# A change to a kernel

A Trainium2 kernel in raw Bass. Each change is traced through the code before it is run; then its result is given, and at the end why.

## The inputs

From the reference program:

~~~python
D_MODEL = 1024
BATCH = 1
SEQ = 256
DEPTH = 2
CHUNK = 128
N_SGU_GROUPS = 8
SGU_WIDTH = D_MODEL
SGU_GROUP = SGU_WIDTH // N_SGU_GROUPS
DIFF_HEAD_DIM = 64
N_DIFF_HEADS = D_MODEL // (2 * DIFF_HEAD_DIM)
DIFF_QK_WIDTH = N_DIFF_HEADS * 2 * DIFF_HEAD_DIM
DIFF_V_WIDTH = N_DIFF_HEADS * 2 * DIFF_HEAD_DIM
Q_BLOCK = 128
ROPE_THETA = 10000.0
N_BRANCH = 2
IN_WIDTH = 2 * SGU_WIDTH + 2 * DIFF_QK_WIDTH + DIFF_V_WIDTH + N_BRANCH * D_MODEL
SPLITS = [SGU_WIDTH, 2 * SGU_WIDTH, 2 * SGU_WIDTH + DIFF_QK_WIDTH,
          2 * SGU_WIDTH + 2 * DIFF_QK_WIDTH,
          2 * SGU_WIDTH + 2 * DIFF_QK_WIDTH + DIFF_V_WIDTH]
D_FF = 2816
ALPHA = (2.0 * DEPTH) ** 0.25
BETA = (8.0 * DEPTH) ** -0.25
LN_EPS = 1e-5
CHUNK_2 = 64
HEAD_DIM = 64
NORM_EPS = 1e-6
D_RWKV = D_MODEL // 2
N_RWKV_HEADS = D_RWKV // HEAD_DIM
D_CONV = D_MODEL // 2
CONV_WIDTH = 31
LORA_DECAY = 64
LORA_ICLR = 64
LORA_GATE = 128
GN_EPS = 1e-5 * HEAD_DIM
CONV_LN_EPS = 1e-5
N_C_LAYERS = DEPTH // 2
def setup_inputs(seed=0):
    out = dict(first_inputs(seed))
    for name, value in second_inputs(seed + 1).items():
        if name != "x":
            out[name + "_2"] = value
    return out
def setup_inputs(seed=0):
    import zlib
    import numpy as np
    out = dict(_drawn_inputs(seed))
    spreads = {}
    factors = {'gate_b': 8.0,
     'sgu_ln_g': 8.0,
     'sgu_ln_b': 8.0,
     'sgu_b': 8.0,
     'diff_ln_g': 8.0,
     'a_lnx_g_2': 4.812,
     'a_lnx_b_2': 3.525,
     'b_ln_g_2': 3.396,
     'b_ln_b_2': 3.613,
     'c_q_norm_g_2': 7.673,
     'c_k_norm_g_2': 8.0}
    for name, (base, spread) in spreads.items():
        noise = np.random.default_rng([zlib.crc32(name.encode()), seed]).standard_normal(out[name].shape)
        drawn = base * np.exp(spread * noise) if base else spread * noise
        out[name] = __import__('jax').numpy.asarray(drawn.astype(out[name].dtype))
    for name, factor in factors.items():
        out[name] = (out[name] * factor).astype(out[name].dtype)
    return out
~~~

## The kernel

This version passes the check below. Parts that the changes do not touch are left out, as marked.

~~~python
import math
from contextlib import ExitStack
import numpy as np
import concourse.bass as bass
import concourse.mybir as mybir
P = 128
T = 256
TB = T // P
D = 1024
KT = D // P
FF = 2816
STEP = 256
STEPS = FF // STEP
BODIES = (STEPS - 3) // 4
# ... lines 15 to 17 left out
UNIT = 2048
# ... lines 19 to 23 left out
HD = 64
# ... lines 25 to 39 left out
class Counts:
    def __init__(self, engine, held):
        self.engine, self.held = engine, held
# ... lines 43 to 45 left out
    def count(self, name, k=1):
        self.seen[name] = self.seen.get(name, 0) + k
    def next(self, name, k=1):
        self.count(name, k)
        return self.so_far(name)
    def hold(self):
        self.engine.sem_inc(self.held, 1)
USED = ("x", "w_in", "gate_b", "sgu_ln_g", "sgu_ln_b", "sgu_w", "sgu_b", "lam", "diff_ln_g", "w_branch", "w_out",
        "ffn_w1", "ffn_w3", "ffn_w2", "ln_g", "ln_b",
        "norm_gains_2", "ffn_w_gate_2", "ffn_w_up_2", "ffn_w_down_2", "a_w_in_2", "a_shift_mu_2",
# ... lines 56 to 58 left out
def program(nc, a, out):
# ... lines 60 to 71 left out
    wf = [sb(f"wf{s}", [P, UNIT])[:, :] for s in range(4)]
# ... lines 73 to 84 left out
    hid = sb("hid", [P, TB, STEP])
    sil = sb("sil", [P, TB, STEP])
# ... lines 87 to 89 left out
    scale = mhalf[:, P:P + 1]
# ... lines 91 to 94 left out
    ssq = sb("ssq", [P, 4])
# ... lines 96 to 109 left out
    for s, (f_at, h_at, l_at) in enumerate(((4096, 6144, 8192), (0, 10240, 12288)), 4):
        wf.append(part(f_at, UNIT))
# ... lines 112 to 125 left out
    rope2 = sil[:, :, :].rearrange("p b n -> p (b n)")
    qh, kh = ([t[:, w, :] for t in (hid, sil)] for w in range(2))
# ... lines 128 to 149 left out
    sumA = wf[5].rearrange("p (j k t) -> p j k t", j=4, k=4)
    sumA_h, sumA_l = (t[5].rearrange("p (j k t) -> p j k t", j=4, k=4) for t in (wh, wl))
    SUM1, SUM2, SUM3, SUM4 = range(4)
    bankX, bankY, bankZ = (bank[i][:, :] for i in (4, 5, 7))
# ... lines 154 to 160 stand in the diff
    new("tr", "xt_hi", "xt_ready", "x_ready", "gen0", "gen1")
    new("var", "rstd", "gains_ld", "dve", "act", "pool")
    new("sgu_ld", "v_ready", "sgw_tr", "sgw_ready", "sgu_mm", "ha_ready")
    new("rope", "rope_tr", "qk_ready")
    new("s_ready0", "s_ready1", "smax", "e_ready", "a_ready", "a_tr", "aT_ready", "o_ready", "o_out")
    new("o_sq", "hb_ready", "gate_on", "m_ready", "small_in", "small_out", "squared", "out_st")
    new("sq", "x_new", "done", "head_var", "head_rstd", "c_ld", "sel_ready", "cumT_ready", "eT1_tr", "eT1_ready")
    new("mu_ld", "ab_ld", "late_ld", "q_ready", "prev0_ld", "prev1_ld", "lmix", "lora_ready", "lora_tr", "loraT_ready", "ups_mm", "za_ready")
    new("sag_ready", "g_ready", "cum_mm", "exp_ready", "tot_mm", "tot_ready", "kk_ready", "k_new", "ab_ready", "rk_ready")
# ... lines 170 to 176 stand in the diff
    def bcast_row(ap, n):
        return bass.AP(tensor=ap.tensor, offset=ap.offset, ap=[[0, P], [1, n]])
    kq, kp = part(0, TB, RW), part(1024, TB, RW)
# ... lines 180 to 213 left out
    gate_up = sil[:, :, :].rearrange("p b n -> p (b n)")
# ... lines 215 to 226 left out
    N_t, D_t, DT_t, Z_t = ([wf[s][:, g * HALF:(g + 1) * HALF].rearrange("p (a t) -> p a t", a=4) for g in range(4)]
# ... lines 228 to 265 left out
    def _(sp):
        c = Counts(sp, SEM["held"])
        def load(s, *pieces, to=None):
            sp.wait_ge(SEM[f"lo{s}"], c.so_far(f"lo{s}"))
            c.count(f"lo{s}")
            for dst, src in pieces:
                sp.dma_start(dst, src).then_inc(SEM[to or f"ld{s}"], 16)
        def rows(w):
            return w.rearrange("(k p) n -> p k n", p=P)
        def up_unit(w1, w3, j, s, h, to=None):
            dst = wf[s].rearrange("p (k n) -> p k n", k=4)
            load(s, *((dst[:, :, m * STEP:(m + 1) * STEP],
                       rows(w)[:, 4 * h:4 * h + 4, ds(j * STEP, STEP)]) for m, w in enumerate((w1, w3))), to=to)
        def up(w1, w3, j, s):
            for h in range(2):
                up_unit(w1, w3, j, s + h, h)
        def down(w2, j, s=2):
            load(s, (wf[s].rearrange("p (k n) -> p k n", k=2), rows(w2[ds(j * STEP, STEP), :])))
        def half_panel(w, col, s, h):
            load(s, (wf[s].rearrange("p (k n) -> p k n", k=4), rows(w)[:, 4 * h:4 * h + 4, ds(col, HALF)]))
# ... lines 286 to 288 left out
        def ffn(w1, w3, w2, led=False, next_led=False, first=False):
            if not led:
                up(w1, w3, 0, 4)
            if not next_led:
                up(w1, w3, 1, 0)
            down(w2, 0)
# ... lines 295 to 297 left out
            for i in range(BODIES):
                ja, jb, jc, jd = range(2 + 4 * i, 6 + 4 * i)
                if i == 0:
                    up_unit(w1, w3, ja, 3, 0)
                    up_unit(w1, w3, ja, 4, 1)
                    down(w2, 1)
                up_unit(w1, w3, jb, 3, 0)
                up_unit(w1, w3, jb, 1, 1)
                down(w2, ja, 0)
                up_unit(w1, w3, jc, 4, 0)
                up_unit(w1, w3, jd, 1, 0, "b12_ld")
# ... lines 309 to 320 stand in the diff
            for dst, src in ((mhalf[:, :], a["c_mhalf"]), (cs, a["c_rope"]), (tri, a["c_tri"]), (laminit, a["c_laminit"]),
                             (negm_f, a["c_negm"]), (identb_f, a["c_identb"])):
                sp.dma_start(dst, src).then_inc(SEM["const_ld"], 16)
        sp.dma_start(ident[:, :], a["c_ident"]).then_inc(SEM["start_ld"], 16)
        sp.dma_start(x[:, :, :], a["x"][0].rearrange("(b p) n -> p b n", p=P)).then_inc(SEM["start_ld"], 16)
        for n in STARTED:
            sp.sem_inc(SEM[n], 1)
        for l in range(DEPTH):
            w1, w3, w2 = (a[n][l] for n in ("ffn_w1", "ffn_w3", "ffn_w2"))
            w_in, w_br, w_out = (a[n][l] for n in ("w_in", "w_branch", "w_out"))
            ffn(w1[0], w3[0], w2[0], first=l == 0)
            for n, pair in enumerate((2, 0, 1, 0, 1, 0, 1, 0, 1, 0, 1, 0, 1)):
# ... lines 333 to 338 left out
            sp.wait_ge(SEM["hb_ready"], c.next("hb_ready", TB))
            up_unit(w1[1], w3[1], 0, 4, 0)
            for p in range(2):
                panel(w_out, p * HALF, p)
            up_unit(w1[1], w3[1], 0, 5, 1)
            ffn(w1[1], w3[1], w2[1], True)
        w1, w3, w2 = a["ffn_w_gate_2"], a["ffn_w_up_2"], a["ffn_w_down_2"]
        ffn(w1[0, 0], w3[0, 0], w2[0, 0])
# ... lines 347 to 350 left out
        load(0, (wf[0].rearrange("p (k n) -> p k n", k=KT), rows(wa)[:, :, 2560:2816]))
# ... lines 352 to 360 left out
        sp.wait_ge(SEM["dt_mm"], c.next("dt_mm", 24))
        up(w1[0, 1], w3[0, 1], 1, 0)
        sp.wait_ge(SEM["y_mm"], c.next("y_mm", TB))
        up(w1[0, 1], w3[0, 1], 0, 4)
        ffn(w1[0, 1], w3[0, 1], w2[0, 1], led=True, next_led=True)
        ffn(w1[1, 0], w3[1, 0], w2[1, 0])
# ... lines 367 to 370 left out
        load(4, (wf[4][:, 0:KT * FOX].rearrange("p (k n) -> p k n", k=KT), rows(wc)[:, :, 4 * D:4 * D + FOX]))
        for col, pair in ((HALF, 0), (D + HALF, 1), (2 * D + HALF, 0), (3 * D, 0), (3 * D + HALF, 1)):
            panel(wc, col, pair)
# ... lines 374 to 379 stand in the diff
            sp.dma_start(out[0].rearrange("(b p) n -> p b n", p=P)[:, b, :], x[:, b, :]).then_inc(SEM["out_st"], 16)
        sp.wait_ge(SEM["out_st"], c.next("out_st", 16 * TB))
    @block.gpsimd
    def _(pool):
        c = Counts(pool, SEM["held"])
        def gains_load(*rows_):
            for i, r in enumerate(rows_):
                pool.dma_start(gains[:, i, :], bcast_row(r, D)).then_inc(SEM["gains_ld"], 16)
        def power(dst, src, n, got, to):
            pool.wait_ge(SEM[got], c.next(got))
            pool.tensor_tensor(dst, src, mhalf[:, 0:n], ALU.pow).then_inc(SEM[to], 1)
        def norm(b):
            power(rstd[:, b:b + 1], ve[:, b:b + 1], 1, "var", "rstd")
        def pre_norm(b):
# ... lines 394 to 407 stand in the diff
            pool.wait_ge(SEM["used5"], c.next("used5", 4))
            for dst, src in ((sgu_gb[:, 0, :], bcast_row(a["sgu_ln_g"][l:l + 1, :], D)),
                             (sgu_gb[:, 1, :], bcast_row(a["sgu_ln_b"][l:l + 1, :], D)),
# ... lines 411 to 419 left out
            layer_norm(l, 1)
            new_x()
            c.count("used5", 3)
# ... lines 423 to 428 stand in the diff
                    pre_norm(b)
# ... lines 430 to 437 stand in the diff
            new_x()
        for p in range(2):
            c.count(f"gen{p}", DIFF_GENS[p] * DEPTH)
            c.count(f"s_ready{p}", DHEADS // 2 * DEPTH)
            c.count("qk_ready", 4 * DEPTH)
        mu = a["a_shift_mu_2"]
# ... lines 444 to 450 stand in the diff
        pool.memset(kp[0:1, 0, :], 0.0).then_inc(SEM["pool"], 1)
        pool.dma_start(k_k, bcast_row(a["a_k_k_2"], RW)).then_inc(SEM["mu_ld"], 16)
        for dst, src in ((lora_up[0:64, :], a["a_decay_up_2"][0]),
# ... lines 454 to 461 left out
        for dst, src in ((gate_up, a["a_gate_up_2"][0]), (k_a, bcast_row(a["a_k_a_2"], RW)),
                         (iclr_base, bcast_row(a["a_iclr_base_2"], RW))):
            pool.dma_start(dst, src).then_inc(SEM["ab_ld"], 16)
        shift(kp, kq, "prev1_ld")
        for dst, src in ((convw_rows[0:31, :], a["b_conv_w_2"][0]), (convw_rows[31:32, :], a["b_conv_b_2"]),
                         (mu_r, bcast_row(mu[0:1, 0:RW], RW))):
# ... lines 468 to 473 left out
        for dst, src in ((r_k, bcast_row(a["a_r_k_2"].rearrange("o h n -> o (h n)"), RW)),
                         (conv_g, bcast_row(a["b_ln_g_2"], RW)), (conv_b, bcast_row(a["b_ln_b_2"], RW)),
                         (lnx_g, bcast_row(a["a_lnx_g_2"], RW)), (lnx_b, bcast_row(a["a_lnx_b_2"], RW))):
# ... lines 477 to 492 left out
        power(h_rstd[:, 0:8], h_sum[:, 0:8], 8, "head_var", "head_rstd")
        for b in range(TB):
            norm(b)
# ... lines 496 to 509 stand in the diff
        pool.wait_ge(SEM["used5"], c.next("used5", 7))
        pool.dma_start(sel[0:SEL, :, :], a["c_sel"]).then_inc(SEM["c_ld"], 16)
        head_norms()
        head_norms()
        pool.wait_ge(SEM["c_ld"], c.next("c_ld", 16 * 7))
        copy(selr, sel[0:SEL, :, :]).then_inc(SEM["sel_ready"], 1)
        head_norms()
# ... lines 517 to 522 stand in the diff
    def _(act):
        c = Counts(act, SEM["held"])
        def prep(s, dmas=1):
            act.wait_ge(SEM[f"ld{s}"], c.next(f"ld{s}", 16 * dmas))
            act.wait_ge(SEM[f"used{s}"], c.so_far(f"used{s}"))
            c.count(f"used{s}")
            act.activation(wh[s], wf[s], ACT.Copy).then_inc(SEM[f"hi{s}"], 1)
        def take_x(b, banks=(6, 7)):
            for r in range(2):
                act.wait_ge(SEM["tr"], c.next("tr"))
                act.activation(xTh[:, 4 * r:4 * r + 4, b * P:(b + 1) * P],
                               bank[banks[r]][:, :].rearrange("p (k t) -> p k t", k=4), ACT.Copy).then_inc(SEM["xt_hi"], 1)
        def cast(s, src):
# ... lines 536 to 541 stand in the diff
        def c_silu(to, src):
            act.activation(to[:, 0:STEP], src[:, 0:STEP], ACT.Silu).then_inc(SEM["h_silu"], 1)
        def silus():
            for b in range(TB):
                silu(b, 4 + b)
        def silu(b, bk):
            act.activation(sil[:, b, :], bank[bk][:, 0:STEP], ACT.Silu).then_inc(SEM["h_silu"], 1)
# ... lines 549 to 551 left out
        def take_hidden(b, i):
            act.wait_ge(SEM["ht_tr"], c.next("ht_tr"))
            act.activation(hTh[i][:, :, b * P:(b + 1) * P],
                           bank[6][:, :].rearrange("p (k t) -> p k t", k=2)[:, :, b * P:(b + 1) * P], ACT.Copy)\
               .then_inc(SEM["ht_hi"], 1)
        def square_sum(b):
# ... lines 558 to 561 left out
            for h in range(2):
                act.activation(y[:, b, h * HALF:(h + 1) * HALF], bank[2 * b + h][:, :], ACT.Square,
                               accum_out=ssq[:, 2 * b + h:2 * b + h + 1]).then_inc(SEM["sq"], 1)
        def new_square_sum(b):
            act.wait_ge(SEM["x_new"], c.next("x_new"))
            act.activation(y[:, b, :], x[:, b, :], ACT.Square, accum_out=ssq[:, 2 * b:2 * b + 1]).then_inc(SEM["sq"], 1)
# ... lines 568 to 588 left out
            prep(2)
        def take_both(i, bk=6):
            act.wait_ge(SEM["ht_tr"], c.next("ht_tr"))
# ... lines 592 to 598 stand in the diff
            c.count("used4")
            half = UNIT // 2
            act.activation(wh[4][:, 0:half], wf[4][:, 0:half], ACT.Copy).then_inc(SEM["first_hi"], 1)
            act.activation(wh[4][:, half:UNIT], wf[4][:, half:UNIT], ACT.Copy).then_inc(SEM["hi4"], 1)
# ... lines 603 to 618 left out
        def ffn(before, after):
# ... lines 620 to 623 left out
            for i in range(BODIES):
                if i == 0:
                    prep(1, 2)
                    prep(3, 2)
                    act.wait_ge(SEM["t_made"], c.next("t_made"))
                    cast(5, wf[5])
# ... lines 630 to 637 left out
                    act.wait_ge(SEM["used1"], c.so_far("used1"))
                    silus()
                    prep(1, 2)
# ... lines 641 to 652 stand in the diff
                act.wait_ge(SEM["c_made"], c.next("c_made"))
                c_silu(C11, C11)
# ... lines 655 to 662 stand in the diff
                c_silu(C22, C22)
                prep(1, 2)
                if i < BODIES - 1:
# ... lines 666 to 668 left out
                if i < BODIES - 1:
# ... lines 670 to 672 left out
                act.wait_ge(SEM["c_made"], c.next("c_made"))
# ... lines 674 to 727 left out
        for l in range(DEPTH):
            ffn(LN if l else None, (1, LN))
            if l == 0:
                act.wait_ge(SEM["const_ld"], c.next("const_ld", 16 * 6))
# ... lines 732 to 743 left out
            def take_panel(n):
                for b in range(TB):
                    act.wait_ge(SEM["rope_tr"], c.next("rope_tr"))
                    act.activation(qkT[:, n // 2, 4 * (n % 2):4 * (n % 2) + 4, b * P:(b + 1) * P],
                                   bank[6 + b][:, :].rearrange("p (h t) -> p h t", h=4), ACT.Copy,
                                   scale=HD ** -0.5 if n < 2 else 1.0).then_inc(SEM["qk_ready"], 1)
# ... lines 750 to 754 left out
            evac(3, 1, lambda b, t: act.activation(val[:, b, 0:HALF], t, ACT.Copy))
            take_panel(3)
            preps(1)
            evac(1, 0, lambda b, t: act.activation(val[:, b, HALF:D], t, ACT.Copy))
# ... lines 759 to 767 left out
            def take_turned():
                act.wait_ge(SEM["a_tr"], c.next("a_tr"))
                act.activation(aT, bank[6][:, 0:384].rearrange("p (k t) -> p k t", k=3), ACT.Copy).then_inc(SEM["aT_ready"], 1)
            def take_output(h):
# ... lines 772 to 777 left out
                act.activation(y[:, :, h * P:(h + 1) * P], bank[7][:, 0:T].rearrange("p (b e) -> p b e", b=TB), ACT.Copy)\
                   .then_inc(SEM["o_out"], 1)
                c.count("o_out")
            for h, s in enumerate((2, 3, 0, 1, 2, 3, 2, 3)):
# ... lines 782 to 812 left out
            ffn(LN, (2, LN) if l < DEPTH - 1 else (2, LN_RMS))
        ffn(LN_RMS, (1, RMS))
# ... lines 815 to 817 left out
        for b in range(TB):
            ins = act.activation(glu[:, b, 0:256], bank[2 * b + 1][:, 256:512], ACT.Copy)
# ... lines 820 to 829 left out
        act.activation(loraT, bank[4][:, :].rearrange("p (w t) -> p w t", w=2), ACT.Copy).then_inc(SEM["loraT_ready"], 1)
        act.wait_ge(SEM["used3"], c.so_far("used3"))
        for b in range(TB):
            act.activation(glu[:, b, 256:512], bank[2 * b + 1][:, 0:256], ACT.Copy)
# ... lines 834 to 836 left out
        act.activation(convw, bank[5][:, 0:P].rearrange("p (c j) -> p c j", c=4), ACT.Copy).then_inc(SEM["cw_ready"], 1)
        prep(2)
        def lora_out(b):
# ... lines 840 to 843 left out
            act.activation(g_t[:, b, :], bank[4][:, :], ACT.Copy).then_inc(SEM["g_ready"], 1)
# ... lines 845 to 851 left out
        for b in range(TB):
            act.wait_ge(SEM["cum_mm"], c.next("cum_mm"))
            act.activation(rho[:, b, :], bank[6 + b][:, :], ACT.Exp, scale=DECAY).then_inc(SEM["exp_ready"], 1)
            act.activation(kappa[:, b, :], bank[6 + b][:, :], ACT.Exp, scale=-DECAY).then_inc(SEM["exp_ready"], 1)
        for b in range(TB):
            act.wait_ge(SEM["cum_mm"], c.next("cum_mm"))
            act.activation(alpha[:, b, :], bank[4 + b][:, :], ACT.Exp, scale=DECAY).then_inc(SEM["exp_ready"], 1)
        prep(0)
        prep(1)
        for b in range(TB):
            act.wait_ge(SEM["glu_tr"], c.next("glu_tr"))
            act.activation(gluT[:, :, CONV - 1 + b * P:CONV - 1 + (b + 1) * P],
                           bank[6 + b][:, :].rearrange("p (c t) -> p c t", c=4), ACT.Copy).then_inc(SEM["gluT_ready"], 1)
        act.wait_ge(SEM["tot_mm"], c.next("tot_mm"))
        act.activation(tot_s, bank[4][:, 0:4], ACT.Exp, scale=DECAY).then_inc(SEM["tot_ready"], 1)
        prep(2)
        def take_rows(g, w, bk):
            act.wait_ge(SEM["rows_tr"], c.next("rows_tr"))
            q = 2 * (g % 2)
            act.activation(rows_T[g // 2][:, q:q + 2, w:4:2, :],
                           bank[bk][:, :].rearrange("p (q w t) -> p q w t", q=2, w=2), ACT.Copy).then_inc(SEM["rows_ready"], 1)
        def copied(dst, i, at, got, to):
            act.wait_ge(SEM[got], c.next(got))
            act.activation(dst[merge_group(i)], bank[at + i % 2][:, :].rearrange("p (a t) -> p a t", a=4), ACT.Copy)\
               .then_inc(SEM[to], 1)
        def taken(dst, b, bk, got, to):
            act.wait_ge(SEM[got], c.next(got))
            act.activation(dst[:, b, :], bank[bk][:, :], ACT.Copy).then_inc(SEM[to], 1)
# ... lines 880 to 889 left out
        for g in range(4):
            act.wait_ge(SEM["dt0_mm"], c.next("dt0_mm"))
            act.activation(DT_t[g], bank[first_dt[g]][:, :].rearrange("p (a t) -> p a t", a=4), ACT.Copy).then_inc(SEM["dt0_ready"], 1)
# ... lines 893 to 909 left out
        def out_x(b, r, bk):
            act.wait_ge(SEM["tr"], c.next("tr"))
            act.activation(xTh[:, 4 * r:4 * r + 4, b * P:(b + 1) * P], bank[bk][:, :].rearrange("p (k t) -> p k t", k=4), ACT.Copy)\
# ... lines 913 to 930 left out
        ffn(RMS, (2, RMS))
        ffn(RMS, (1, RMS))
        into_mixer(RMS)
        def norm_in(s, at, half, squares=fsq):
            act.wait_ge(SEM[f"used{s}"], c.so_far(f"used{s}"))
            for b in range(TB):
                ins = act.activation(y[:, b, half * HALF:(half + 1) * HALF], bank[2 * b + at][:, :], ACT.Copy)
# ... lines 938 to 941 left out
        def take_heads(w, half, banks=(6, 7)):
# ... lines 943 to 972 left out
        act.activation(wh[4][:, 0:KT * FOX], wf[4][:, 0:KT * FOX], ACT.Copy).then_inc(SEM["hi4"], 1)
# ... lines 974 to 977 left out
        act.activation(fabs, fabs, ACT.Exp, scale=-1.0).then_inc(SEM["act"], 1)
# ... lines 979 to 981 left out
        evac(3, 0, lambda b, t: act.activation(fval[:, b, 0:HALF], t, ACT.Copy))
# ... lines 983 to 1000 left out
        evac(1, 0, lambda b, t: act.activation(fval[:, b, HALF:D], t, ACT.Copy))
# ... lines 1002 to 1027 left out
        ffn(RMS, None)
        square_sum(1)
    @block.vector
    def _(dve):
        c = Counts(dve, SEM["held"])
        def low(s):
# ... lines 1034 to 1036 left out
            dve.tensor_tensor(wl[s], wf[s], wh[s].bitcast(f32), ALU.subtract).then_inc(SEM[f"lo{s}"], 1)
        def low_of(s, src):
            dve.wait_ge(SEM[f"hi{s}"], c.next(f"hi{s}"))
            c.count(f"used{s}")
            c.count(f"lo{s}")
            dve.tensor_tensor(wl[s], src, wh[s].bitcast(f32), ALU.subtract).then_inc(SEM[f"lo{s}"], 1)
# ... lines 1043 to 1045 left out
        def block_sums():
# ... lines 1047 to 1053 left out
            dve.tensor_tensor(s3, A(0, 0, xTh), A(1, 0, xTh), ALU.subtract)
            settle(dve.tensor_tensor(s4, A(0, 0, xTl), A(1, 0, xTl), ALU.subtract))
            dve.tensor_tensor(s1, s1, s2, ALU.add)
            settle(dve.tensor_tensor(s3, s3, s4, ALU.add))
            settle(dve.tensor_tensor(s2, s1, A(0, 0, xTh), ALU.subtract))
            settle(dve.tensor_tensor(s2, s2, A(0, 0, xTl), ALU.subtract))
            settle(dve.tensor_tensor(s4, A(0, 1, xTh), s2, ALU.subtract))
            dve.tensor_tensor(s4, s4, A(0, 1, xTl), ALU.add).then_inc(SEM["t_made"], 1)
            c.count("t_made")
        def block_of(to, part, bk):
            dve.tensor_tensor(to, part, bk, ALU.add).then_inc(SEM["c_made"], 1)
        def c_gated(to, up, half):
            dve.wait_ge(SEM["h_silu"], c.next("h_silu"))
            dve.scalar_tensor_tensor(to[:, 0:STEP], to[:, 0:STEP], half, up[:, STEP:2 * STEP], ALU.mult, ALU.mult)\
# ... lines 1068 to 1075 left out
        def take_x(b, banks=(6, 7)):
            for r in range(2):
                dve.wait_ge(SEM["xt_hi"], c.next("xt_hi"))
                at = slice(4 * r, 4 * r + 4), slice(b * P, (b + 1) * P)
                dve.tensor_tensor(xTl[:, at[0], at[1]], bank[banks[r]][:, :].rearrange("p (k t) -> p k t", k=4),
                                  xTh[:, at[0], at[1]].bitcast(f32), ALU.subtract).then_inc(SEM["xt_ready"], 1)
                c.count("xt_ready")
        def gated(b, bk, half):
            dve.wait_ge(SEM["h_silu"], c.next("h_silu"))
            return dve.scalar_tensor_tensor(hid[:, b, :], sil[:, b, :], half, bank[bk][:, STEP:2 * STEP], ALU.mult, ALU.mult)
        def take_hidden(b, i):
            dve.wait_ge(SEM["ht_hi"], c.next("ht_hi"))
            at = slice(b * P, (b + 1) * P)
            dve.tensor_tensor(hTl[i][:, :, at], bank[6][:, :].rearrange("p (k t) -> p k t", k=2)[:, :, at],
                              hTh[i][:, :, at].bitcast(f32), ALU.subtract).then_inc(SEM["ht_ready"], 1)
# ... lines 1091 to 1102 left out
        def normalise(dst, src, gb, b, to, meanwhile=None):
            settle(dve.scalar_tensor_tensor(src[:, b, :], src[:, b, :], mv[:, b, 0:1], gb[:, 0, :], ALU.subtract, ALU.mult))
# ... lines 1105 to 1107 left out
            dve.scalar_tensor_tensor(dst[:, b, :], src[:, b, :], rstd[:, b:b + 1], gb[:, 1, :], ALU.mult, ALU.add)\
               .then_inc(SEM[to], 1)
# ... lines 1110 to 1112 left out
        def pre_var(b):
            dve.wait_ge(SEM["sq"], c.next("sq"))
            dve.tensor_scalar(ve[:, b:b + 1], ssq[:, 2 * b:2 * b + 1], 1.0 / D, RMS_EPS, ALU.mult, ALU.add)\
               .then_inc(SEM["pre_var"], 1)
        def pre(b, gain):
            dve.wait_ge(SEM["pre_rstd"], c.next("pre_rstd"))
            dve.scalar_tensor_tensor(y[:, b, :], x[:, b, :], rstd[:, b:b + 1], gain, ALU.mult, ALU.mult)\
               .then_inc(SEM["x_ready"], 1)
        class LayerNorm:
            def __init__(self, then_rms=False):
                self.then_rms, self.last, self.to_rms, self.layer_norm = then_rms, False, then_rms, True
# ... lines 1124 to 1133 left out
            def pre_variance(self, b):
                if self.then_rms:
                    pre_var(b)
            def pre_scaled(self, b):
                if self.then_rms:
                    pre(b, first_gain)
        class RmsNorm:
            def __init__(self, factor, last=False):
                self.factor, self.last, self.to_rms, self.layer_norm = factor, last, not last, False
            def variance(self, b):
# ... lines 1144 to 1146 left out
                settle(dve.tensor_tensor(ssq[:, 2 * b:2 * b + 1], ssq[:, 2 * b:2 * b + 1], ssq[:, 2 * b + 1:2 * b + 2], ALU.add))
                dve.tensor_scalar(ve[:, b:b + 1], ssq[:, 2 * b:2 * b + 1], 1.0 / (D * self.factor ** 2),
# ... lines 1149 to 1158 left out
            def pre_variance(self, b):
                if not self.last:
                    pre_var(b)
            def pre_scaled(self, b):
                if not self.last:
                    pre(b, gains[:, 1, :])
        def take_both(i, bk=6):
            dve.wait_ge(SEM["ht_hi"], c.next("ht_hi"))
            dve.tensor_tensor(hTl[i][:, :, :], bank[bk][:, :].rearrange("p (k t) -> p k t", k=2),
                              hTh[i][:, :, :].bitcast(f32), ALU.subtract).then_inc(SEM["ht_ready"], 1)
        def first_head(half):
            cols = UNIT // 2
            take_x(0)
            dve.wait_ge(SEM["first_hi"], c.next("first_hi"))
            dve.tensor_tensor(wl[4][:, 0:cols], wf[4][:, 0:cols], wh[4][:, 0:cols].bitcast(f32), ALU.subtract)\
               .then_inc(SEM["first_lo"], 1)
# ... lines 1175 to 1177 left out
            dve.tensor_tensor(wl[4][:, cols:UNIT], wf[4][:, cols:UNIT], wh[4][:, cols:UNIT].bitcast(f32), ALU.subtract)\
# ... lines 1179 to 1219 left out
        def ffn(before, after, half, first=False):
# ... lines 1221 to 1224 left out
            for i in range(BODIES):
# ... lines 1226 to 1238 left out
                low(4)
                take_both(1)
                dve.wait_ge(SEM["b12_ld"], c.next("b12_ld", 32))
# ... lines 1242 to 1258 stand in the diff
                block_of(C11, part_1, bankY)
# ... lines 1260 to 1266 stand in the diff
                c_gated(C22, C22, half)
                low(1)
                if i < BODIES - 1:
# ... lines 1270 to 1274 left out
                if i < BODIES - 1:
# ... lines 1276 to 1287 left out
            if after.layer_norm:
# ... lines 1289 to 1308 left out
        def out_of_mixer(norm):
            norm.variance(0)
            norm.scaled(0)
            norm.pre_variance(0)
            norm.pre_scaled(0)
# ... lines 1314 to 1320 stand in the diff
            if l == 0:
                dve.wait_ge(SEM["const_ld"], c.next("const_ld", 16 * 6))
            into_mixer(ln)
# ... lines 1324 to 1362 left out
            settle(dve.tensor_tensor(lam_c[:, 2:3], lam_c[:, 1:2], lam_c[:, 0:1], ALU.subtract))
            settle(dve.tensor_tensor(lam_c[:, 2:3], lam_c[:, 2:3], laminit[:, l, 0:1], ALU.subtract))
# ... lines 1365 to 1383 left out
            def maxima(h):
                dve.wait_ge(SEM[f"s_ready{h % 2}"], c.next(f"s_ready{h % 2}"))
                for j in range(4):
                    at = slice(0, P) if j < 2 else slice(P, P + T)
                    ins = dve.tensor_reduce(att[:, j:j + 1], bank[score_banks[h % 2][j % 2]][:, at], X, ALU.max, negate=True)
# ... lines 1389 to 1409 left out
            for h, s in enumerate((None, None, None, None, 2, 3, 2, 3)):
# ... lines 1411 to 1418 left out
                if s is not None:
# ... lines 1420 to 1473 left out
            ffn(ln, norm, 0.5)
        rms = RmsNorm(0.5)
        c.count("o_ready", 8 * DEPTH)
        ffn(norm, rms, 1.0)
# ... lines 1478 to 1485 left out
        for b in range(TB):
            ins = dve.tensor_tensor(lora_m[:, b, :], bank[2 * b + 1][:, 0:LORA], lora_q[:, b, :], ALU.subtract)
        ins.then_inc(SEM["gen1"], 1)
        def unmixed(dst, mu, at, s=None):
            if s is not None:
# ... lines 1491 to 1495 left out
            for b in range(TB):
                ins = dve.tensor_tensor(dst[:, b, :], bank[2 * b + at][:, :], kq[:, b, :], ALU.subtract)
# ... lines 1498 to 1554 left out
        def masked(dst, bk, mask, got, to):
            dve.wait_ge(SEM[got], c.next(got))
            dve.tensor_tensor(dst, bank[bk][:, :].rearrange("p (a t) -> p a t", a=4), four(mask), ALU.mult).then_inc(SEM[to], 1)
# ... lines 1558 to 1658 left out
        def out_x(b, r, bk):
            dve.wait_ge(SEM["xt_hi"], c.next("xt_hi"))
            at = slice(4 * r, 4 * r + 4), slice(b * P, (b + 1) * P)
            dve.tensor_tensor(xTl[:, at[0], at[1]], bank[bk][:, :].rearrange("p (k t) -> p k t", k=4),
                              xTh[:, at[0], at[1]].bitcast(f32), ALU.subtract).then_inc(SEM["xt_ready"], 1)
# ... lines 1664 to 1707 left out
        def half_x(b, r, bk):
            dve.wait_ge(SEM["xt_hi"], c.next("xt_hi"))
            at = slice(4 * r, 4 * r + 4), slice(b * P, (b + 1) * P)
            dve.tensor_tensor(xTl[:, at[0], at[1]], bank[bk][:, :].rearrange("p (k t) -> p k t", k=4),
                              xTh[:, at[0], at[1]].bitcast(f32), ALU.subtract).then_inc(SEM["xt_ready"], 1)
# ... lines 1713 to 1744 left out
        dve.tensor_tensor(wl[4][:, at], wf[4][:, at], wh[4][:, at].bitcast(f32), ALU.subtract).then_inc(SEM["lo4"], 1)
# ... lines 1746 to 1827 left out
        ffn(full, last, 1.0)
# ... lines 1829 to 1831 left out
    def _(pe):
        c = Counts(pe, SEM["held"])
# ... lines 1834 to 1867 left out
        def turn(b, src, ready, banks=(6, 7)):
# ... lines 1869 to 1881 left out
        def down(s, i, b, ks, first=False, last=False):
            t = slice(b * P, (b + 1) * P)
            for k in ks:
                for n in range(2):
                    r = slice(k * D + n * HALF, k * D + (n + 1) * HALF)
                    ins = three(bank[2 * b + n][:, :], hTh[i][:, k, t], hTl[i][:, k, t], wh[s][:, r], wl[s][:, r],
                                first and k == 0, last and k == 1)
            return ins
# ... lines 1890 to 1895 left out
        def both_down(s, i):
            pe.wait_ge(SEM["ht_ready"], c.next("ht_ready"))
            pe.wait_ge(SEM[f"lo{s}"], c.next(f"lo{s}"))
            for b in range(TB):
                ins = down(s, i, b, (0, 1))
# ... lines 1901 to 1906 left out
        def product(s, lhs, o, start, freed=None):
            pe.wait_ge(SEM[f"lo{s}"], c.next(f"lo{s}"))
            for q, (lh, ll) in enumerate(lhs):
# ... lines 1910 to 1929 left out
        def first_head():
# ... lines 1931 to 1934 left out
            pe.wait_ge(SEM["first_lo"], c.next("first_lo"))
# ... lines 1936 to 1955 left out
            down(2, 1, 0, (0, 1), first=True)
            down(2, 1, 1, (0, 1), first=True).then_inc(SEM["used2"], 1)
            pe.wait_ge(SEM["h_ready"], c.next("h_ready", 2))
            both_hidden()
        def skewed_head(src, ready):
# ... lines 1961 to 1970 left out
            down(2, 1, 0, (0, 1), first=True)
# ... lines 1972 to 1980 left out
            down(2, 1, 1, (0, 1), first=True).then_inc(SEM["used2"], 1)
            hidden(1)
        def ffn(src, ready, nxt):
# ... lines 1984 to 1987 left out
            for i in range(BODIES):
# ... lines 1989 to 2008 left out
                pe.wait_ge(SEM["snap"], c.next("snap"))
# ... lines 2010 to 2013 left out
                pe.wait_ge(SEM["snap"], c.next("snap"))
                product(0, A_sum(SUM1), bankX, False)
                both_down(4, 0)
                pe.wait_ge(SEM["snap"], c.next("snap"))
                product(2, A_sum(SUM4), bankX, False)
                pe.wait_ge(SEM["c_made"], c.next("c_made", 2))
                product(3, A(1, 1), bankZ, False, "used5" if i == BODIES - 1 else None)
                c.count("c_made")
# ... lines 2022 to 2028 left out
            down(2, 0, 0, (0,))
            hidden(0)
            down(2, 0, 0, (1,))
            pe.wait_ge(SEM["ht_ready"], c.next("ht_ready"))
            pe.wait_ge(SEM["lo3"], c.next("lo3"))
            down(3, 1, 0, (0, 1), last=True).then_inc(SEM["half"], 1)
            for h in range(2):
                unit(h, h, 1, bank[5][:, :])
            down(2, 0, 1, (0,))
            hidden(1)
            down(2, 0, 1, (1,)).then_inc(SEM["used2"], 1)
            if nxt is not None:
                turn(0, nxt, "x_ready", (4, 7))
            pe.wait_ge(SEM["ht_ready"], c.next("ht_ready"))
            down(3, 1, 1, (0, 1), last=True).then_inc(SEM["used3"], 1)
# ... lines 2044 to 2064 left out
        def turn_panel(n):
            for b in range(TB):
                pe.wait_ge(SEM["rope"], c.next("rope"))
                if 0 < n < 3:
                    pe.wait_ge(SEM["qk_ready"], c.next("qk_ready"))
                for q in range(4):
# ... lines 2071 to 2077 stand in the diff
            ffn(x, "x_ready" if l else None, x)
            if l == 0:
                pe.wait_ge(SEM["const_ld"], c.next("const_ld", 16 * 6))
# ... lines 2081 to 2197 left out
            ffn(x, "x_ready", x if l < DEPTH - 1 else y)
        c.count("e_ready", 4 * 8 * DEPTH)
        ffn(y, "x_ready", y)
# ... lines 2201 to 2255 left out
        def turn_rows(g, pair, bk):
            for i in range(2):
                q = 2 * (g % 2) + i
                for w, t in enumerate(pair):
# ... lines 2260 to 2308 left out
        def four_products(bk, left, right, to):
            for i in range(4):
                ins = pe.matmul(bank[bk][:, i * P:(i + 1) * P], left[:, i, :], right[:, i, :], start=True, stop=True)
            ins.then_inc(SEM[to], 1)
# ... lines 2313 to 2446 left out
        def turn_heads(half, banks=(6, 7)):
# ... lines 2448 to 2468 left out
        def turn_pairs():
# ... lines 2470 to 2472 left out
            for m, bk, to in ((1, 7, "eT1_tr"), (0, 6, "a_tr")):
                for j in range(3):
                    ins = pe.transpose(bank[bk][:, j * P:(j + 1) * P], fe_t[:, m, j * P:(j + 1) * P], ident[:, :])
                ins.then_inc(SEM[to], 1)
# ... lines 2477 to 2582 left out
    before, up_to = r[:, None] < r[None, :], r[:, None] <= r[None, :]
# ... lines 2584 to 2616 left out
~~~

## The check

Each version is built for the chip and then run in the instruction-level simulator with its race detector on. The run must end, and the outputs must be finite and agree with the reference within bounds. A version can fail by a data race, a semaphore race, a deadlock, NaN or inf, wrong values, a read of memory that it has not written, or a refusal by the build. The simulator fills memory that was never written with NaN and refuses most reads of bytes that still belong to an earlier tile. The race detector takes semaphore waits and drains, with what follows from them, as order. Queue order serves between TensorE's matmuls and transposes, except in the row-tile case below; on another engine it does not order a compute instruction's write after an earlier compute instruction's read, whatever the distance. It also counts as data races, when nothing orders them, two engines on one PSUM bank and 32-partition quadrant, reads included; two matmuls from different row tiles of one tiling mode into one bank and quadrant; and two Pool instructions in which different Q7 cores both read or both write the same 16 partitions, the cores being counted from each operand's start partition. A wait on an engine's compute instruction covers its earlier compute instructions. Most reads of SBUF or PSUM bytes last written under another tensor's name are refused, padding included.

## Change 1, to the kernel above

~~~diff
--- before.py
+++ after.py
@@ -154,7 +154,7 @@
     names = []
     def new(*ns):
         names.extend(ns)
-    new("held", "start_ld", "const_ld", "warm", "zeros", "first_hi", "first_lo", "half", "pre_var", "pre_rstd")
+    new("held", "start_ld", "const_ld", "first_hi", "first_lo", "half", "pre_var", "pre_rstd")
     for s in range(SLOTS):
         new(f"ld{s}", f"hi{s}", f"lo{s}", f"used{s}")
     new("up", "pb", "h_silu", "h_ready", "ht_tr", "ht_hi", "ht_ready")
@@ -170,7 +170,7 @@
     new("cw_tr", "cw_ready", "glu_ready", "glu_tr", "gluT_ready", "conv_done", "convT", "conv_n", "yb_ready", "v_in")
     new("rows_tr", "rows_ready", "gram_mm", "gram_ready", "n_ready", "turned", "z_mm", "zp_ready", "d_mm", "d_ready", "dt_mm", "dt_ready")
     new("w_mm", "w_ready", "u_mm", "u_ready", "s_mm", "state_in", "y_mm", "yc_ready", "yc_sq", "ya_ready")
-    new("b12_ld", "b22_ld", "t_made", "snap", "c_made")
+    new("b12_ld", "b22_ld", "t_made", "snap", "c_made", "t_sum")
     new("made", "gram_made", "d0_ready", "dt0_mm", "dt0_ready", "rk_made", "bonus_done", "post_made")
     SEM = {n: ctx.enter_context(nc.semaphore(n)) for n in names}
     block = ctx.enter_context(nc.Block())
@@ -309,12 +309,16 @@
                 up_unit(w1, w3, jd, 3, 1, "b22_ld")
                 up_unit(w1, w3, jc, 2, 1)
                 sp.wait_ge(SEM["lo3"], c.so_far("lo3"))
+                sp.wait_ge(SEM["act"], c.next("act", 2))
                 down(w2, jb, 4)
                 for n in ("lo0", "lo2", "lo3"):
                     c.count(n)
                 up(w1, w3, jd + 1, 0)
-                down(w2, jc, 4 if i < BODIES - 1 else 5)
+                if i < BODIES - 1:
+                    down(w2, jc, 4)
                 sp.wait_ge(SEM["lo3"], c.so_far("lo3"))
+                if i == BODIES - 1:
+                    down(w2, jc, 5)
                 down(w2, jd, 2)
             down(w2, STEPS - 1, 3)
         def constants_in():
@@ -374,6 +378,7 @@
         for p in range(2):
             panel(a["c_w_out_2"][0], (1 - p) * HALF, p)
         sp.wait_ge(SEM["hb_ready"], c.next("hb_ready", 2 * TB))
+        c.count("act")
         ffn(w1[1, 1], w3[1, 1], w2[1, 1])
         for b in range(TB):
             sp.wait_ge(SEM["done"], c.next("done"))
@@ -394,14 +399,30 @@
             power(rstd[:, b:b + 1], ve[:, b:b + 1], 1, "pre_var", "pre_rstd")
         def new_x():
             pool.wait_ge(SEM["x_ready"], c.next("x_ready", TB))
-        def layer_norm(l, i):
+        def weight_sums(w1, w3):
+            def add(j, h, s):
+                pool.wait_ge(SEM["act"], c.next("act"))
+                to = wf[s].rearrange("p (k n) -> p k n", k=4)
+                for m, w in enumerate((w1, w3)):
+                    pool.dma_start(to[:, :, m * STEP:(m + 1) * STEP],
+                                   w.rearrange("(k p) n -> p k n", p=P)[:, 4 * h:4 * h + 4, j * STEP:(j + 1) * STEP],
+                                   accum_op=ALU.add).then_inc(SEM["t_sum"], 16)
+            for i in range(BODIES):
+                add(5 + 4 * i, 1, 1)
+                pool.wait_ge(SEM["t_sum"], c.next("t_sum", 32))
+                add(4 + 4 * i, 1, 5)
+                c.count("t_sum", 32)
+        def layer_norm(l, i, w1=None, w3=None):
             gains_load(a["ln_g"][l, i:i + 1, :], a["ln_b"][l, i:i + 1, :])
+            if w1 is not None:
+                weight_sums(w1, w3)
             for b in range(TB):
                 norm(b)
-        pool.memset(ssq[:, 0:1], 0.0).then_inc(SEM["warm"], 1)
+        pool.memset(ssq[:, 0:1], 0.0).then_inc(SEM["pool"], 1)
+        c.count("pool")
         pool.wait_ge(SEM["const_ld"], c.next("const_ld", 16 * 6))
         for l in range(DEPTH):
-            layer_norm(l, 0)
+            layer_norm(l, 0, a["ffn_w1"][l][0], a["ffn_w3"][l][0])
             new_x()
             gb = a["gate_b"][l]
             gains_load(gb[0:1, :], gb[1:2, :])
@@ -423,6 +444,7 @@
             gains_load(a["ln_g"][l, 2:3, :], a["ln_b"][l, 2:3, :])
             if l == DEPTH - 1:
                 pool.dma_start(first_gain, bcast_row(a["norm_gains_2"][0, 0:1, :], D)).then_inc(SEM["gains_ld"], 16)
+            weight_sums(a["ffn_w1"][l][1], a["ffn_w3"][l][1])
             for b in range(TB):
                 norm(b)
                 if l == DEPTH - 1:
@@ -430,8 +452,10 @@
             new_x()
         g2 = a["norm_gains_2"]
         copy = pool.tensor_copy
-        def two_norms(l, post, pre_l, pre):
+        def two_norms(l, post, pre_l, pre, ffn=None):
             gains_load(g2[l, post:post + 1, :], g2[pre_l, pre:pre + 1, :])
+            if ffn is not None:
+                weight_sums(a["ffn_w_gate_2"][l, ffn], a["ffn_w_up_2"][l, ffn])
             for b in range(TB):
                 norm(b)
                 pre_norm(b)
@@ -444,7 +468,7 @@
         for dst, src in ((mu_lora, bcast_row(mu[0:1, 1536:1792], LORA)), (mu_k, bcast_row(mu[0:1, RW:2 * RW], RW)),
                          (decay_base, bcast_row(a["a_decay_base_2"], RW))):
             pool.dma_start(dst, src).then_inc(SEM["mu_ld"], 16)
-        two_norms(0, 1, 0, 2)
+        two_norms(0, 1, 0, 2, 0)
         pool.dma_start(gflat[:, 0:1538], a["c_masks"]).then_inc(SEM["ab_ld"], 16)
         pool.wait_ge(SEM["used5"], c.next("used5", 4))
         pool.memset(lora_p[0:1, 0, :], 0.0)
@@ -496,14 +520,14 @@
         power(h_rstd[:, 8:16], h_sum[:, 8:16], 8, "head_var", "head_rstd")
         pool.wait_ge(SEM["ya_ready"], c.next("ya_ready", TB))
         two_norms(0, 3, 0, 4)
-        two_norms(0, 5, 1, 0)
+        two_norms(0, 5, 1, 0, 1)
         loads = [(fbias, a["c_forget_bias_2"].rearrange("o d -> d o")), (ones_c, a["c_ones"][0:FOX, 0:1])]
         for w, n in enumerate(("c_q_norm_g_2", "c_k_norm_g_2")):
             for m in range(2):
                 loads.append((qk_gain[m * HD:(m + 1) * HD, w:w + 1], a[n].rearrange("o d -> d o")))
         for dst, src in loads:
             pool.dma_start(dst, src).then_inc(SEM["c_ld"], 16)
-        two_norms(1, 1, 1, 2)
+        two_norms(1, 1, 1, 2, 0)
         def head_norms():
             for b in range(TB):
                 power(frs[:, b, :], fss[:, b, :], 8, "head_var", "head_rstd")
@@ -517,6 +541,8 @@
         head_norms()
         two_norms(1, 3, 1, 4)
         gains_load(g2[1, 5:6, :], g2[1, 5:6, :])
+        c.count("act")
+        weight_sums(a["ffn_w_gate_2"][1, 1], a["ffn_w_up_2"][1, 1])
         for b in range(TB):
             norm(b)
     @block.scalar
@@ -536,6 +562,9 @@
             act.wait_ge(SEM[f"used{s}"], c.so_far(f"used{s}"))
             c.count(f"used{s}")
             act.activation(wh[s], src, ACT.Copy).then_inc(SEM[f"hi{s}"], 1)
+        def negate(to, src):
+            act.activation(to, src, ACT.Copy, scale=-1.0).then_inc(SEM["act"], 1)
+            c.count("act")
         def snapshot(to, s):
             act.wait_ge(SEM[f"used{s}"], c.so_far(f"used{s}"))
             act.activation(to, bankX, ACT.Copy).then_inc(SEM["snap"], 1)
@@ -592,7 +621,7 @@
             act.activation(hTh[i][:, :, :], bank[bk][:, :].rearrange("p (k t) -> p k t", k=2), ACT.Copy)\
                .then_inc(SEM["ht_hi"], 1)
         def first_head():
-            act.wait_ge(SEM["warm"], c.next("warm"))
+            act.wait_ge(SEM["pool"], c.next("pool"))
             act.activation(ssq[:, 1:2], ssq[:, 0:1], ACT.Silu)
             take_x(0)
             act.wait_ge(SEM["ld4"], c.next("ld4", 32))
@@ -641,12 +670,16 @@
                 prep(4, 2)
                 take_both(1)
                 prep(2, 2)
-                act.wait_ge(SEM["t_made"], c.next("t_made", 3))
+                act.wait_ge(SEM["t_made"], c.next("t_made"))
+                negate(wf[1], wf[1])
+                act.wait_ge(SEM["t_made"], c.next("t_made"))
                 cast(3, wf[4])
+                negate(wf[5], wf[4])
                 act.wait_ge(SEM["used1"], c.so_far("used1"))
                 silus()
+                cast(0, wf[0])
+                act.wait_ge(SEM["t_sum"], c.next("t_sum", 32))
                 cast(1, wf[1])
-                cast(0, wf[0])
                 take_both(0)
                 snapshot(part_1, 4)
                 prep(4)
@@ -655,8 +688,8 @@
                 act.wait_ge(SEM["b22_ld"], c.next("b22_ld", 32))
                 cast(2, wf[3])
                 snapshot(part_v, 3)
-                act.wait_ge(SEM["t_made"], c.next("t_made"))
-                cast(3, wf[2])
+                act.wait_ge(SEM["t_sum"], c.next("t_sum", 32))
+                cast(3, wf[5])
                 snapshot(part_5, 0)
                 prep(0, 2)
                 act.wait_ge(SEM["c_made"], c.next("c_made"))
@@ -1242,17 +1275,14 @@
                 dve.wait_ge(SEM["lo0"], c.so_far("lo0"))
                 dve.tensor_tensor(wf[0], wf[1], wf[4], ALU.subtract).then_inc(SEM["t_made"], 1)
                 dve.wait_ge(SEM["b22_ld"], c.next("b22_ld", 32))
-                dve.tensor_tensor(wf[1], wf[3], wf[1], ALU.subtract).then_inc(SEM["t_made"], 1)
-                dve.wait_ge(SEM["t_made"], c.next("t_made", 2))
-                dve.tensor_tensor(wf[4], wf[1], wf[4], ALU.add).then_inc(SEM["t_made"], 1)
+                dve.wait_ge(SEM["t_made"], c.next("t_made"))
+                dve.tensor_tensor(wf[4], wf[3], wf[0], ALU.subtract).then_inc(SEM["t_made"], 1)
                 low(2)
                 both_gated(half)
-                dve.wait_ge(SEM["t_made"], c.next("t_made"))
-                dve.tensor_tensor(wf[2], wf[2], wf[4], ALU.subtract).then_inc(SEM["t_made"], 1)
                 low_of(3, wf[4])
-                low_of(1, wf[1])
                 low_of(0, wf[0])
                 take_both(0)
+                low_of(1, wf[1])
                 dve.wait_ge(SEM["t_made"], c.next("t_made"))
                 dve.wait_ge(SEM["snap"], c.next("snap"))
                 dve.wait_ge(SEM["used2"], c.so_far("used2"))
@@ -1260,7 +1290,7 @@
                 low(4)
                 c_gated(C11, C11, half)
                 low_of(2, wf[3])
-                low_of(3, wf[2])
+                low_of(3, wf[5])
                 dve.wait_ge(SEM["snap"], c.next("snap", 2))
                 block_of(C22, part_5, bankZ)
                 low(0)
@@ -1314,7 +1344,7 @@
             low(0)
             take_x(0)
         norm = None
-        dve.memset(sil[:, 0, 0:P], 0.0).then_inc(SEM["zeros"], 1)
+        dve.memset(sil[:, 0, 0:P], 0.0).then_inc(SEM["first_lo"], 1)
         for l in range(DEPTH):
             ln = LayerNorm()
             ffn(norm, ln, 0.5, l == 0)
@@ -2071,7 +2101,7 @@
                     ins = pe.transpose(bank[6 + b][:, q * P:(q + 1) * P],
                                        y[:, b, (n % 2) * HALF + q * P:(n % 2) * HALF + (q + 1) * P], ident[:, :])
                 ins.then_inc(SEM["rope_tr"], 1)
-        pe.wait_ge(SEM["zeros"], c.next("zeros"))
+        pe.wait_ge(SEM["first_lo"], c.next("first_lo"))
         busy(12, 0, sil[:, 0, 0:P])
         pe.wait_ge(SEM["start_ld"], c.next("start_ld", 16 * 2))
         for l in range(DEPTH):
~~~

### Trace

**Step 1. Hunks in order.**
- Names: "warm" and "zeros" go, "t_sum" comes.
- sync: an added `sp.wait_ge(SEM["act"], c.next("act", 2))` before `down(w2, jb, 4)`. In the last body `down(w2, jc, 5)` moves behind the second lo3 wait. A `c.count("act")` precedes the last ffn.
- gpsimd: new `weight_sums` accumulates weights by DMA into wf[1] and wf[5]. It is called from `layer_norm`, the l loop, `two_norms` and the tail. The ssq memset now raises "pool".
- scalar: new `negate`; wf[1] negated in place, wf[5] = -wf[4]; casts reordered; t_sum waits; `cast(3, wf[5])`.
- vector: two t_made operations in place of four; `low_of(1)` moved behind `take_both(0)`; `low_of(3, wf[5])`; the sil memset raises first_lo.
- tensor: waits first_lo instead of zeros.

**Step 2. Algebra.** Slots: wf[4] = jc half 0 (b11), wf[1] = jd half 0 (b12), wf[3] = jd half 1 (b22), wf[2] = jc half 1 (b21).
- Before: wf0 = b12-b11, wf1 = b22-b12, wf4 = b22-b12+b11, wf2 = b21-wf4.
- After: wf0 is the same, and `dve.tensor_tensor(wf[4], wf[3], wf[0], ALU.subtract)` gives b22-b12+b11. wf1 is -b12 plus the DMA of `add(5 + 4 * i, 1, 1)`; jd = 5+4i, half 1, is b22, so wf1 = b22-b12. wf5 is -wf4 plus `add(4 + 4 * i, 1, 5)`; jc half 1 is b21, so wf5 = b21-wf4.

All four match. BODIES = (11-3)//4 = 2, so j reaches 9 and columns end at 2560, inside 2816. The view `p (k n)`, k=4, with column halves m, is that of `up_unit`.

**Step 3. t_made counts.** `block_sums` adds 1 per ffn, and each body now adds 2. Scalar waits one for the sums and 1+1 per body. Vector counts the sums itself, waits once before writing wf[4], and keeps the later `c.next("t_made")`: 2 per body. Net, two increments left with two waited counts on each engine; the totals agree on both engines.

**Step 4. Vector hazards around wf[4].** The second operation overwrites wf[4], which the first read, and reads wf[0], which the first wrote. Its own t_made wait settles both. Does `low_of(3, wf[4])`, without the old wait, read wf[4] too early? It waits hi3, raised by `cast(3, wf[4])`, which follows scalar's second t_made wait. `low_of(0, wf[0])` closes likewise through hi0.

**Step 5. wf[1].** Vector reads it in the first operation. Scalar's first t_made wait precedes `negate(wf[1], wf[1])`, and it covers b12_ld, which vector waited. Pool waits act, then issues two accumulating DMAs into disjoint column halves. The Trainium skill's DMA page warns that an accumulate reads its destination and writes later, so any other access must wait for the full count. Scalar waits t_sum 32 before `cast(1, wf[1])`, and `low_of(1)` waits hi1. sync's reload through `up(w1, w3, jd + 1, 0)` waits lo1, which counts jb's low and this one. No access is left inside the window.

**Step 6. wf[5].** Could the negate hit a reader of the old contents? In body 0 wf[5] holds sumA, cast by scalar itself. The slot-5 low is not among the printed body lines; it must be in left-out lines before `low(4)` for the second t_made to cover it, and nothing printed contradicts that. In body 1 the old reader is body 0's `low_of(3, wf[5])`, earlier on vector than body 1's t_made. Scalar's `cast(3, wf[5])` of body 0 is also covered, because that low waited hi3.

The second accumulate waits for act's second count, and `cast(3, wf[5])` waits t_sum 64. The final load is now behind lo3. sync's lo3 counts are jb 1, jd 2, explicit 3. Waiting for 3 means `low_of(3, wf[5])` is done, so the moved load is safe.

**Step 7. wf[4] reload.** Scalar now also reads wf[4] in the second negate, after the cast. The first lo3 wait already covers that read: `low_of(3, wf[4])` follows `both_gated`, which waits h_silu from the silus behind the negate. The added act wait of 2 covers it directly: body 0 waits 2, body 1 waits 4, the next ffn 6 and 8.

**Step 8. act and t_sum over the kernel.** There are eight ffns: two per l, four later. Calls of `weight_sums`: `layer_norm(l, 0, ...)` twice, the l loop twice, `two_norms` (0,1), (0,5), (1,1), and the tail: eight, with weights in the same order. Only the activation on fabs is printed as another act increment; it falls before the last ffn, and sync and pool each count 1 there. Scalar's `negate` counts its own. Lines around fabs are left out; a foreign waiter on act is not printed.

t_sum: pool waits 32 before issuing the second pair, so 32 has one meaning. The next body's first pair waits act 3, issued by scalar after it waited t_sum 64. No mixed increments remain.

**Step 9. Reused names.** "pool": the memset makes 1, scalar waits 1, pool counts it, so the later kp memset meets 2. "first_lo": vector raises 1, tensor waits 1, then `first_head` waits 2; both increments come from vector in order. The warm reader of ssq and the reader of sil keep their order.

**Step 10. Deadlock.** Scalar now stands on t_sum before `cast(1)` and `take_both(0)`. Pool needs only the negates, b22 and b21 straight from DRAM; its earlier const_ld wait depends on loads. `first` has no use in the printed part of sync's ffn from the bodies on, so those loads come before them.

Vector now does `take_both(0)` before `low_of(1)`. If tensor needed lo1 before its transposes for hidden 0, a ring would close. bankX still holds part_1 until the first snap, and that snapshot follows `take_both(0)`; the SUM2 and SUM3 products are not printed, but the span between the first two snap waits is left out and has room for them. The old low order 3, 1, 0 fits products 3, 1, 0 after that snap. The ring is then open: transposes, take_both, snap, product(1).

sync's act wait depends on t_made and used3, not on `down(w2, jb, 4)`. Silus come before the t_sum wait, so `both_gated` is not held.

**Step 11. Legality.** Accumulating during DMA belongs to SWDGE, and pool issues it. Copy with scale -1.0 is an ordinary activation. Semaphores shrink by one net.

**Step 12. Weighing.** No fault is found on the printed lines. The riskiest new access is the accumulate into wf[5], closed before it by act's second count and after it by `act.wait_ge(SEM["t_sum"], c.next("t_sum", 32))`. Residual risk lies in the unseen product order on tensor and unseen waiters on act and pool. A pass is forecast.

Verdict before the run: it passes the check (chance of passing: 81 in 100).

### Result

The version passed the check. It also gave the right result on a Trainium2 chip.

## Why change 1 passed

A near version failed with a data race:

~~~text
RaceCondition: Single-core race (core 0)
WRITE(wf1) without proper synchronization with prior op WRITE(wf1) that updates t_sum to 912, but this WRITE only waited on t_sum >= 896. Both are SDMA packets (numbered per (queue, engine) ring, over the whole run, in the order their producers registered them): prior is packets on SWDGE queue 0 (qPoolDynamic) engines 0,1,2,3,4,5,6,7,8,9,10,11,12,13,14,15 (#131 on engine 0); current is packets on HWDGE queue of SP (qSPDynamicHW) engines 0,1,2,3,4,5,6,7,8,9,10,11,12,13,14,15 (#525 on engine 0): different DMA queues, and nothing but a waited semaphore orders packets across queues. Remedy: wait t [cut]
[cut]
~~~

From that version to this one:

~~~diff
--- before.py
+++ after.py
@@ -379,4 +379,5 @@
             panel(a["c_w_out_2"][0], (1 - p) * HALF, p)
         sp.wait_ge(SEM["hb_ready"], c.next("hb_ready", 2 * TB))
+        c.count("act")
         ffn(w1[1, 1], w3[1, 1], w2[1, 1])
         for b in range(TB):
@@ -541,4 +542,5 @@
         two_norms(1, 3, 1, 4)
         gains_load(g2[1, 5:6, :], g2[1, 5:6, :])
+        c.count("act")
         weight_sums(a["ffn_w_gate_2"][1, 1], a["ffn_w_up_2"][1, 1])
         for b in range(TB):
~~~

The risky place is the shared semaphore "act" in the last ffn. Each ffn runs two bodies with two `negate` calls, so seven ffns raise act to 28. `act.activation(fabs, fabs, ACT.Exp, scale=-1.0)` then makes it 29 before the eighth. `c.count("act")`, on gpsimd before the last `weight_sums` and on sync before the last `ffn`, skips that increment: pool's first `add` waits for 30, sync's first `down(w2, jb, 4)` for 31.

Without those lines pool would wait for 29, already met by the Exp. Its accumulate into wf[1] could then start before `negate(wf[1], wf[1])`, even before sync loads wf[1]. The message shows this: seven ffns raise t_sum to 7 * 128 = 896, so the write that "updates t_sum to 912" is the first accumulate of the eighth ffn. The SP write known only to follow 896 is one of sync's loads of wf[1] in the eighth ffn, up to and including `up_unit(w1, w3, jd, 1, 0, "b12_ld")` of its first body; the message does not say which, and the accumulate should follow them all. Sync's missing count likewise makes its wait 30, one negate short before the reload of wf[4]; the message shows no race there.

The rule, from the code and message: a counted wait does not cover an increment later than the one it really counts. The DMA page adds that nothing else holds bytes under an accumulate.

The trace in hindsight. Step 8 decided it: it found the fabs increment and the count of 1 on sync and pool, though it did not work out 28, 29 and 30. Recounted, eight calls of `weight_sums`, t_made at two per body, lo3 at three in the last body and the act waits of 2, 4, 6, 8 all hold.

Step 6 assumed an unprinted slot-5 low, and step 10 guessed tensor's product order from left-out lines. The pass settles both, and the doubt in step 8 about unseen act waiters, for this run; the chip run agreed. The waiters behind the reused "pool" in step 9 are also unprinted.

To carry over. When a change adds increments to an existing semaphore and waits on it from new engines, total every increment over the whole program, and check that each new waiter counts the older increments that fall between its own, above all where the wait guards an accumulating DMA.
